# Modulated transformer block with three attention branches and a gated feed-forward layer

A Trainium2 kernel in Tile, and a series of changes to it. Each change is traced through the code, then its result is given.

The kernel runs one block over 256 tokens: modulation vectors, a normalisation, projections, three attention branches with gates, an output projection, and a SwiGLU feed-forward layer. A typical projection weight tile is loaded by the Sync queue into a room chosen by `raw_tile`, split into high and low float32r halves by Scalar and Vector in `halve`, and multiplied by three matmuls in `mm3`. In the feed-forward stages `paired` computes two weight blocks together from sums and differences of tiles, so that fewer products are needed. Named tags of the pool `slot` have one slot each and are handed from stage to stage, while `raw`, `whi`, `wlo`, `acc` and `misc` have four. Semaphores and slot releases follow from the tracked reads and writes, and `prio` and `issue_after` shape the schedule.

## The inputs

The reference program's inputs, by name, type and shape:

~~~text
x: float32 [1, 256, 2048]
c: float32 [1, 2048]
w_ada: float32 [1, 2048, 12288]
b_ada: float32 [1, 12288]
norm1_gain: float32 [1, 2048]
norm2_gain: float32 [1, 2048]
w_in: float32 [1, 2048, 13840]
sb_q_gain: float32 [1, 128]
sb_k_gain: float32 [1, 128]
dil_q_gain: float32 [1, 128]
dil_k_gain: float32 [1, 128]
w_gla_a: float32 [1, 16, 512]
b_gla_a: float32 [1, 512]
gla_out_gain: float32 [1, 256]
w_br_sb: float32 [1, 768, 2048]
w_br_dil: float32 [1, 256, 2048]
w_br_gla: float32 [1, 1024, 2048]
w_out: float32 [1, 2048, 2048]
w_ffn_in: float32 [1, 2048, 11264]
w_ffn_out: float32 [1, 5632, 2048]
~~~

## The kernel

This version passes the check below. Parts that the changes do not touch are left out, as marked.

~~~python
from contextlib import ExitStack, contextmanager, nullcontext
import numpy as np
import concourse.bass as bass
import concourse.tile as tile
from concourse import mybir
from concourse.masks import make_identity
from concourse._compat import with_exitstack
F32 = mybir.dt.float32
F32R = mybir.dt.float32r
U8 = mybir.dt.uint8
AF = mybir.ActivationFunctionType
ALU = mybir.AluOpType
AX = mybir.AxisListType
P = 128
T = 256
NT = T // P
D = 2048
KC = D // P
DFF = 5632
NB = 512
EPS = 1e-6
COL_A = 7680
COL_G = 7696
N_SB = 6
N_DIL = 6
N_GLA = 4
SEG_SHIFT1, SEG_SCALE1, SEG_GATE1, SEG_SHIFT2, SEG_SCALE2, SEG_GATE2 = range(6)
RATE_IN, RATE_MID, RATE_FFN = 0.8, 0.6, 0.4
DEFER = 4
AHEAD = 4000
WARM = (22, 43, 10, 3)
FIN = 13
GROUPS = ((0, 3), (3, 7), (7, 11), (11, 16))
PIECES = ((0, 3), (3, 4), (7, 4), (11, 2), (13, 3))
GLA_LEVELS = (1, 2, 4, 8, 16, 32, 64)
NFF = 11
RANK = 16
ROW_N1, ROW_N2, ROW_SBQ, ROW_SBK, ROW_DILQ, ROW_DILK, ROW_GB, ROW_GG = 16, 32, 48, 49, 50, 51, 52, 56
def shape_constants():
# ... lines 40 to 46 left out
    for window, dil in ((128, 1), (512, 4), (2048, 16)):
        ok = (delta >= 0) & (delta % dil == 0) & (delta <= window)
        dist.append(np.where(ok, delta, 1e30).astype(np.float32))
    dist = np.stack(dist, axis=1)
    masks = []
    for lv in GLA_LEVELS:
        seg = (i[:, None] // (2 * lv)) == (i[None, :] // (2 * lv))
        masks.append(seg & ((i[:, None] // lv) % 2 == 0) & ((i[None, :] // lv) % 2 == 1))
    masks.append(i[:, None] == i[None, :])
    masks = np.stack(masks, axis=1).astype(np.float32)
    return {"k_low": low, "k_causal": causal, "k_dist": dist, "k_lvl": masks}
@with_exitstack
def trunk(ctx: ExitStack, tc: tile.TileContext, I, out):
    nc = tc.nc
    const = ctx.enter_context(tc.tile_pool(name="const", bufs=1))
    slot = ctx.enter_context(tc.tile_pool(name="slot", bufs=1))
    wp = ctx.enter_context(tc.tile_pool(name="wp", bufs=4))
    sp = ctx.enter_context(tc.tile_pool(name="sp", bufs=3))
    psa = ctx.enter_context(tc.tile_pool(name="psa", bufs=4, space=bass.MemoryType.PSUM))
    psm = ctx.enter_context(tc.tile_pool(name="psm", bufs=4, space=bass.MemoryType.PSUM))
    far = ctx.enter_context(tc.tile_pool(name="far", bufs=1, space=bass.MemoryType.DRAM))
    uid = [0]
    def nm(base):
        uid[0] += 1
        return f"{base}_{uid[0]}"
    def S(tag, shape, dtype=F32):
        return slot.tile(shape, dtype, tag=tag, name=nm(tag))
    def small(shape, dtype=F32, bufs=8):
        return sp.tile(shape, dtype, tag="tiny", name=nm("tiny"), bufs=bufs)
    def scr(shape, dtype=F32):
        return sp.tile(shape, dtype, tag="scr", name=nm("scr"))
    def acc_bank(shape=None):
        return psa.tile(shape or [P, NB], F32, tag="acc", name=nm("acc"))
    def misc_bank(shape):
        return psm.tile(shape, F32, tag="misc", name=nm("misc"))
    @contextmanager
    def prio(offset=AHEAD):
        with tc.high_priority(offset=offset):
            start = tc.cur_priority
            yield
            n = tc.cur_priority - start
        tc.cur_priority += n
# ... lines 89 to 92 left out
    def tick(n):
        state["due"] = state.get("due", 0.0) + n
        while state["due"] >= 1.0:
            state["due"] -= 1.0
            for work in (bg, after):
                if work and next(work[0], "end") == "end":
                    work.pop(0)
    def flush():
        while bg or after:
            tick(1)
    def load_weights(src, k0, k1, b, w=NB, spare=(), ahead=True):
        parts = []
        step = (2 * NB) // w
        with prio() if ahead else nullcontext():
            for ka in range(k0, k1, step):
                n = min(step, k1 - ka)
                raw = raw_tile(src, ka, b, n)
                i = len(spare) - (k1 - ka)
                if i >= 0:
                    hi = S(spare[i], [P, step, w], F32R)
                    lo = S(spare[i + 1], [P, step, w], F32R)
                else:
                    hi, lo = halves_room()
                with tc.issue_after(state["casts_after"]) if "casts_after" in state else nullcontext():
                    halve(hi[:, :n, :], lo[:, :n, :], raw[:, :n, :])
                parts += [(hi[:, i, :], lo[:, i, :]) for i in range(n)]
        return parts
    rooms = {"extra": (), "n": 0}
    def raw_tile(src, ka, b, n=2):
        i = rooms["n"] % (4 + len(rooms["extra"]))
        rooms["n"] += 1
        if i < 4:
            raw = wp.tile([P, 2, NB], F32, tag="raw", name=nm("raw"))
        else:
            raw = S(rooms["extra"][i - 4], [P, 2, NB])
        nc.sync.dma_start(raw[:, :n, :], src[b][:, ka : ka + n, :])
        return raw
    def halves_room():
        return [wp.tile([P, 2, NB], F32R, tag=tag, name=nm(tag), bufs=4) for tag in ("whi", "wlo")]
    def halve(hi, lo, raw):
        nc.scalar.copy(hi, raw)
        state["split"] = nc.vector.tensor_tensor(lo, raw, hi.bitcast(F32), op=ALU.subtract)
    def mm3(ps, lh, ll, rh, rl, start, stop, seeded=False):
        nc.tensor.matmul(ps, lh, rh, start=start, stop=False, skip_group_check=seeded)
        nc.tensor.matmul(ps, lh, rl, start=False, stop=False, skip_group_check=seeded)
        state["mm"] = nc.tensor.matmul(ps, ll, rh, start=False, stop=stop, skip_group_check=seeded)
    def block(pss, act, src, k0, k1, b, base=0, w=None, tiles=range(NT), go_on=False, more=False, seeded=False):
        if w is None:
            w = load_weights(src, k0, k1, b)
        for k in range(k0, k1):
            if (k - k0) % 2 == 0 and tiles[-1] == NT - 1:
                tick(state["rate"])
            if k - k0 == DEFER and later:
                with tc.issue_after(state["mm"].ins), prio():
                    later.pop()()
            wh, wl = w[k - k0]
            for t in tiles:
                h, l = act(base + k, t)
                mm3(pss[t], h, l, wh, wl, k == k0 and not go_on, k == k1 - 1 and not more, seeded)
    def split_from_psum(hi, lo, ps):
        nc.scalar.copy(hi, ps)
        nc.vector.tensor_tensor(lo, ps, hi.bitcast(F32), op=ALU.subtract)
    ident = const.tile([P, P], F32, name="ident")
    make_identity(nc, ident)
    made = next(i for i in reversed(nc.cur_bb.bb.instructions) if i.engine == mybir.EngineType.Pool)
    eps_c = const.tile([P, 3], F32, name="eps_c")
    nc.vector.memset(eps_c[:, 2:3], 1.0)
    ones_r = const.tile([P, P], F32R, name="ones_r")
    nc.vector.tensor_copy(ones_r, eps_c[:, 2:3].to_broadcast([P, P]))
# ... lines 162 to 164 left out
    nc.scalar.preload_act_table_set("natural_log_exp_and_others")
    first = prio(40000)
    first.__enter__()
    def by_chunk(name):
        return I[name].rearrange("o (k p) -> (o k) p", p=P)
    crow = S("H7", [P, P])
    nc.sync.dma_start(crow[0:KC, :], by_chunk("c"))
    c_ps = misc_bank([P, KC])
    c_turn = nc.tensor.transpose(c_ps, crow[:KC, :], ident[:KC, :KC])
    csil = const.tile([P, KC], F32, name="csil")
# ... lines 175 to 178 left out
    nc.vector.tensor_mul(csil, ctmp, c_ps)
    first.__exit__(None, None, None)
    rows = S("H6", [P, P])
    brow = S("H5", [P, P])
    vec = const.tile([P, 58], F32, name="vec")
    bada = const.tile([P, 96], F32, name="bada")
    def load_vectors():
        nc.sync.dma_start(rows[16:32, :], by_chunk("norm1_gain"))
        nc.sync.dma_start(brow[0:96, :], by_chunk("b_ada"))
        nc.sync.dma_start(rows[32:48, :], by_chunk("norm2_gain"))
        with tc.issue_after(made):
            for r, name in (
                (ROW_SBQ, "sb_q_gain"),
# ... lines 192 to 199 left out
    def turn_vectors():
        cols_ps = misc_bank([P, 64])
        nc.tensor.transpose(cols_ps[:, :58], rows[:58, :], ident[:58, :58])
        nc.scalar.copy(vec, cols_ps[:, :58])
        bada_ps = misc_bank([P, 96])
        state["row_turn"] = nc.tensor.transpose(bada_ps, brow[:96, :], ident[:96, :96])
        nc.scalar.copy(bada, bada_ps)
    def rsqrt_parts(ss, inv_n, shape):
        v = small(shape)
        nc.vector.tensor_scalar(v, ss, inv_n, EPS, op0=ALU.mult, op1=ALU.add)
        y = small(shape)
        nc.scalar.activation(y, v, AF.Ln)
        nc.scalar.activation(y, y, AF.Exp, scale=-0.5)
        z = small(shape)
        nc.vector.scalar_tensor_tensor(z, y, y, v, op0=ALU.mult, op1=ALU.mult)
        nc.vector.tensor_scalar(z, z, -0.5, 1.5, op0=ALU.mult, op1=ALU.add)
        return y, z
    def rsqrt(ss, inv_n, shape):
        v = small(shape)
        nc.vector.tensor_scalar(v, ss, inv_n, EPS, op0=ALU.mult, op1=ALU.add)
        y = small(shape)
        nc.scalar.activation(y, v, AF.Ln)
        nc.scalar.activation(y, y, AF.Exp, scale=-0.5)
        z = small(shape)
        nc.vector.tensor_mul(z, y, y)
        nc.vector.tensor_mul(z, z, v)
        nc.vector.tensor_scalar(z, z, -0.5, 1.5, op0=ALU.mult, op1=ALU.add)
        nc.vector.tensor_mul(y, y, z)
        return y
    w_ada = I["ada_rest"]
    def ada_mac(acc, raw, k):
        c = csil[:, k : k + 1]
        if k == 0:
            nc.vector.tensor_scalar(acc, raw, c, None, op0=ALU.mult)
        else:
            nc.vector.scalar_tensor_tensor(acc, raw, c, acc, op0=ALU.mult, op1=ALU.add)
    ADA_TAGS = ("T4", "T5", "OS0", "OS1", "OS2", "OD")
    mod1 = const.tile([P, 2, KC], F32, name="mod1")
    def ada_group(k0, k1, tags=ADA_TAGS, between=None):
# ... lines 239 to 242 left out
        for i in range(pieces):
# ... lines 244 to 247 left out
            for k in range(KC):
                with prio():
                    raw = S(tags[count % len(tags)], [P, 2, w])
                    nc.sync.dma_start(raw, I[f"ada_{a}_{m}"][k])
                    with tc.issue_after(state["macs_after"]) if "macs_after" in state else nullcontext():
                        ada_mac(acc, raw, k)
                count += 1
                if k < KC - 1:
                    yield
            if between is not None:
                between()
            with prio():
                c = slice(a - k0, a - k0 + m)
                sums = small([P, 2, m])
# ... lines 262 to 267 left out
    def column_sum(ps, acc):
        return nc.tensor.matmul(ps, acc, ones[:, 0:1], start=True, stop=True)
    def turned_sums(dst, acc, behind=None):
        n = dst.shape[1]
        ps = misc_bank([P, n, P])
        for i in range(n):
            with tc.issue_after(behind) if behind is not None else nullcontext():
                nc.tensor.transpose(ps[:, i, :], acc[:, i * P : (i + 1) * P], ident)
        nc.vector.reduce_sum(dst, ps, axis=AX.X)
    def finish_columns(ps, dst, seg, k0, gain_row=None):
        n = dst.shape[1]
        o = seg * KC + k0
        nc.vector.tensor_tensor(dst, ps, bada[:, o : o + n], op=ALU.add)
        if gain_row is not None:
            g = vec[:, gain_row + k0 : gain_row + k0 + n]
            state["finish"] = nc.vector.scalar_tensor_tensor(dst, dst, 1.0, g, op0=ALU.add, op1=ALU.mult)
    ring = {"tags": ("AR0", "AR1"), "n": 0}
    def araw(shape, dtype=F32):
        ring["n"] += 1
        return S(ring["tags"][ring["n"] % len(ring["tags"])], shape, dtype)
    macs = []
    def mac():
        acc, j, k, raw, done = macs.pop(0)
        with tc.issue_after(state["split"].ins):
            ada_mac(acc[j], raw, k)
        if done is not None:
            after.append(done)
    def ada_segment_steps(acc, seg, done):
        for k in range(KC):
            for j in range(2):
                while len(macs) >= len(ring["tags"]):
                    mac()
                raw = araw([P, 2 * NB])
                c0 = (seg - 2) * D + j * 2 * NB
                with prio():
                    nc.sync.dma_start(raw, w_ada[k * P : (k + 1) * P, c0 : c0 + 2 * NB])
                macs.append((acc, j, k, raw, done if (k, j) == (KC - 1, 1) else None))
                yield
    def last_macs():
        while macs:
            mac()
            yield
    xT = [S(f"T{j}", [P, 4, T]) for j in range(4)]
    xin = [S(f"A{9 + j}", [P, 2, NB]) for j in range(4)]
    def load_x():
        for t in range(NT):
            for hf in range(2):
                nc.sync.dma_start(
                    xin[2 * t + hf].rearrange("p a b -> p (a b)"),
                    I["x"][t * P : (t + 1) * P, hf * 2 * NB : (hf + 1) * 2 * NB],
                )
    def norm1():
# ... lines 320 to 335 left out
        act(z, z, AF.Identity, bias=eps_c[:, 1:2], scale=-0.5)
        diag = S("H3", [P, NT, P])
        for t in range(NT):
            act(col(r, t), col(y, t), AF.Copy, scale=col(z, t))
            act(diag[:, t, :], ident, AF.Copy, scale=col(r, t))
        for j in range(4):
            for t in range(NT):
                ps = misc_bank([P, 4, P])
                for i in range(4):
                    xs = xin[2 * t + j // 2][:, j % 2, i * P : (i + 1) * P]
                    state["turn"] = nc.tensor.matmul(ps[:, i, :], xs, diag[:, t, :], start=True, stop=True)
                state["turned"] = nc.scalar.copy(xT[j][:, :, t * P : (t + 1) * P], ps)
    def keep_warm(n):
        ps = acc_bank()
        for _ in range(n):
            state["warm"] = nc.tensor.matmul(ps, ones_r, wide, start=True, stop=True)
    wide = S("H2", [P, NB], F32R)
    nc.vector.tensor_copy(wide, ones[:, 0:1].to_broadcast([P, NB]))
    hT = ([S(f"H{j}", [P, 4, T], F32R) for j in range(4)], [S(f"H{4 + j}", [P, 4, T], F32R) for j in range(4)])
    def make_h(k, sh, sc, early=False):
        src = xT[k // 4][:, k % 4, :]
        hf = scr([P, T])
        hi = hT[0][k // 4][:, k % 4, :]
        done = nc.scalar.activation(hi, src, AF.Identity, bias=sh, scale=sc)
        state.setdefault("h_first", done)
        state["h_hi"] = done
        if early:
            nc.vector.tensor_scalar(hf, src, sc, sh, op0=ALU.mult, op1=ALU.add)
        else:
            nc.scalar.activation(hf, src, AF.Identity, bias=sh, scale=sc)
        state["h_lo"] = nc.vector.tensor_tensor(hT[1][k // 4][:, k % 4, :], hf, hi.bitcast(F32), op=ALU.subtract)
    def h_at(k, t):
        c = slice(t * P, (t + 1) * P)
        return hT[0][k // 4][:, k % 4, c], hT[1][k // 4][:, k % 4, c]
    w_in = I["w_in"]
    A = [None] * 13
# ... lines 372 to 374 left out
    LAST = len(GROUPS) - 1
    def proj_block(g, b, w=None, carry=False):
# ... lines 377 to 380 left out
        if seeded:
            with prio():
                for t in range(NT):
                    nc.scalar.copy(pss[t], A[b][:, t, :])
            go_on = True
        block(pss, h_at, w_in, k0, k1, b, w=w, go_on=go_on, more=carry, seeded=seeded)
        if carry:
            carried.append(pss)
            return
        with prio():
            first = A[b] is None
            if first:
                A[b] = S(f"A{b}", [P, NT, NB])
            for t in range(NT):
                if first or seeded:
                    nc.scalar.copy(A[b][:, t, :], pss[t])
                else:
                    nc.vector.tensor_add(A[b][:, t, :], A[b][:, t, :], pss[t])
    gains = [None] * len(GROUPS)
    def h_group(g):
        k0, k1 = GROUPS[g]
        sh, sc = gains[g]
        for k in range(k0, k1):
            make_h(k, sh[:, k - k0 : k - k0 + 1], sc[:, k - k0 : k - k0 + 1], g == 0)
    early = []
    def first_group():
        k0, n = GROUPS[0]
        w = n * P
        tags = tuple(f"A{j}" for j in range(9)) + ADA_TAGS
        raws = []
        def load(ks):
            for k in ks:
                raw = S(tags[k % len(tags)], [P, 2, w])
                nc.sync.dma_start(raw, I[f"ada_{k0}_{n}"][k])
                raws.append(raw)
# ... lines 416 to 435 left out
        def last_mac(q):
            return ada_mac(acc[:, :, chunk(q)], raws[KC - 1][:, :, chunk(q)], KC - 1)
# ... lines 438 to 471 left out
    qg_sb = const.tile([P, 2], F32, name="qgains")
# ... lines 473 to 504 left out
    def head(c, t):
        return A[c // 4][:, t, (c % 4) * P : (c % 4 + 1) * P]
    def head2(c):
        return A[c // 4][:, :, (c % 4) * P : (c % 4 + 1) * P]
    def heads(b):
        return A[b].rearrange("p t (h d) -> p t h d", d=P)
# ... lines 511 to 530 left out
    def qk_turn(parts, behind=None):
        for b, h0, h1, gain in parts:
            for h in range(h0, h1, 2):
                ps = misc_bank([P, NT, 2, P])
                for t in range(NT):
                    for i in range(2):
                        with tc.issue_after(behind) if behind is not None else nullcontext():
                            nc.tensor.transpose(ps[:, t, i, :], heads(b)[:, t, h + i, :], ident)
                nc.scalar.activation(heads(b)[:, :, h : h + 2, :], ps, AF.Copy, scale=gain(h))
# ... lines 540 to 550 left out
        def on_diagonal(x):
            d = x.rearrange("p (b c) -> p b c", c=P)[:, 0:3:2, :]
            nc.vector.tensor_mul(d, d, both)
# ... lines 554 to 638 left out
        def at(x, h, t):
            return x[:, h * T + t * P : h * T + (t + 1) * P]
        def scatter_diagonal():
            for t in range(NT):
                ps = misc_bank([P, N_GLA, P])
                for h in range(N_GLA):
                    nc.tensor.matmul(ps[:, h, :], at(kT, h, t), at(qT, h, t), start=True, stop=True)
                nc.vector.copy_predicated(
                    sc_same[:, t * N_GLA : (t + 1) * N_GLA, :],
                    lvl[:, len(GLA_LEVELS), :].unsqueeze(1).to_broadcast([P, N_GLA, P]), ps
                )
# ... lines 650 to 688 left out
        def vh(h, t):
            return A[11 + h // 2][:, t, (h % 2) * T : (h % 2 + 1) * T]
# ... lines 691 to 711 left out
    def dilated():
        qk_turn(dil_parts, state["mm"].ins)
        prob = [S(f"T{j}", [P, 2, W3]) for j in range(3)]
        mx = const.tile([P, NT, N_DIL], F32, name="dmax")
        sm = const.tile([P, NT, N_DIL], F32, name="dsum")
# ... lines 717 to 735 left out
        G = lambda x, g: x[:, :, 2 * g : 2 * g + 2]
# ... lines 737 to 746 left out
    def mixture_rows(prob, sm, lse, den, spans):
        G = lambda x, g: x[:, :, 2 * g : 2 * g + 2]
        coef = const.tile([P, NT, N_DIL], F32, name="dcoef")
        for g in range(3):
            nc.vector.tensor_mul(G(coef, g), G(sm, g), den)
        nc.vector.reciprocal(coef, coef)
        nc.vector.tensor_mul(coef, coef, lse)
        for h in range(N_DIL):
            p = prob[h // 2][:, h % 2, :]
            for t, (a, b) in enumerate(spans):
                nc.vector.tensor_scalar(p[:, a:b], p[:, a:b], coef[:, t, h : h + 1], None, op0=ALU.mult)
    def mixture(prob):
        oT = S("OD", [P, 2, 2, T], F32R)
        for j in range(2):
            o = misc_bank([P, T])
            for g in range(3):
# ... lines 763 to 769 left out
                pT = scr([P, W3])
                nc.scalar.copy(pT, pt)
                nc.tensor.matmul(o, head(cv, 0), pT[:, 0:T], start=g == 0, stop=False)
                nc.tensor.matmul(o[:, P:T], head(cv, 1), pT[:, T:W3], start=False, stop=g == 2)
# ... lines 774 to 776 left out
    def columns(seg, acc):
        for _ in range(4):
            yield
        v = const.tile([P, KC], F32, name=nm("mod2"))
        for i in range(0, KC, 4):
            turned_sums(v[:, i : i + 4], acc[:, i * P : (i + 4) * P], state["mm"].ins)
            yield
        finish_columns(v, v, seg, 0, ROW_N2 if seg == SEG_SCALE2 else None)
        mod2[seg] = v
    def rows_of(name, seg, acc):
        quarters = [a[:, c : c + NB] for a in acc for c in (0, NB)]
        for j, q in enumerate(quarters):
            br = scr([1, NB])
            nc.sync.dma_start(br, I["b_ada"][:, seg * D + j * NB : seg * D + (j + 1) * NB])
            nc.vector.tensor_add(q[0:1, :], q[0:1, :], br)
            yield
        for _ in range(4):
            yield
        for q in quarters:
            ps = misc_bank([P, NB])
            for c in (slice(0, T), slice(T, NB)):
                hl = S("T6", [P, 2, T], F32R)
                hi, lo = hl[:, 0, :], hl[:, 1, :]
                nc.scalar.copy(hi, q[:, c])
                nc.vector.tensor_tensor(lo, q[:, c], hi.bitcast(F32), op=ALU.subtract)
                yield
                yield
                with tc.issue_after(state["mm"].ins):
                    nc.tensor.matmul(ps[:, c], ones_r, hi, start=True, stop=False)
                    nc.tensor.matmul(ps[:, c], ones_r, lo, start=False, stop=True)
            nc.scalar.copy(q, ps)
            yield
        state[name] = quarters
    def halves(acc):
        return [acc[:, : 2 * NB], acc[:, 2 * NB :]]
    def background():
        for seg in (SEG_SHIFT2, SEG_GATE1, SEG_SCALE2):
            if seg == SEG_GATE1:
                acc = [S(f"T{4 + j}", [P, 2 * NB]) for j in range(2)]
                yield from ada_segment_steps(acc, seg, rows_of("gate1", seg, acc))
            else:
                acc = S("ada", [P, D])
                yield from ada_segment_steps(halves(acc), seg, columns(seg, acc))
        yield from last_macs()
    bg.append(background())
    for b in range(0, 3):
        proj_block(LAST, b)
# ... lines 824 to 836 left out
    for j in range(2):
        pss = [acc_bank() for _ in range(NT)]
        block(pss, h_at, w_in, 0, KC, 13 + j)
        r = S(f"A{j}", [P, NT, NB])
        with prio():
            for t in range(NT):
                nc.scalar.copy(r[:, t, :], pss[t])
        rr.append(r)
        if j == 0:
            groups = dilated()
    gtags = (("A2", "A3", "A4"), ("A7", "A8", "T0"))
    gates = {}
    def gate_block(n, br):
        pss = [acc_bank() for _ in range(NT)]
        block(pss, h_at, w_in, 0, KC, 15 + 4 * br + n)
        g = S(gtags[n % 2][br], [P, NT, NB])
        with prio():
            for t in range(NT):
                if n == 0:
                    nc.scalar.copy(g[:, t, :], pss[t])
                else:
                    nc.scalar.activation(g[:, t, :], pss[t], AF.Sigmoid)
        gates[n, br] = g
# ... lines 860 to 876 left out
    for j in range(2):
        hi = S(gtag[0][j], [P, 4, T], F32R)
        lo = S(gtag[1][j], [P, 4, T], F32R)
        for t in range(NT):
# ... lines 881 to 885 left out
            for par in range(2):
                gcol = vec[:, ROW_GG + par : ROW_GG + par + 1]
                src = ps[:, par:4:2, :]
                dh = hi[:, par:4:2, t * P : (t + 1) * P]
                dl = lo[:, par:4:2, t * P : (t + 1) * P]
                nc.scalar.activation(dh, src, AF.Copy, scale=gcol)
                nc.vector.scalar_tensor_tensor(dl, src, gcol, dh.bitcast(F32), op0=ALU.mult, op1=ALU.subtract)
        ogT[0].append(hi)
        ogT[1].append(lo)
    def sb_at(k, t):
        c = slice(t * P, (t + 1) * P)
        return sb_hi[k // 2][:, k % 2, c], sb_lo[k // 2][:, k % 2, c]
    def dil_at(k, t):
        c = slice(t * P, (t + 1) * P)
        return od[:, 0, k, c], od[:, 1, k, c]
    def gla_at(k, t):
        c = slice(t * P, (t + 1) * P)
        return ogT[0][k // 4][:, k % 4, c], ogT[1][k // 4][:, k % 4, c]
    ytags = (("A9", "A10"), ("A0", "A1"), ("T1", "T2"), ("A5", "A6"))
    yT = []
    def transpose_split(src, hi, lo, t):
        ps = misc_bank([P, 4, P])
        for i in range(4):
            nc.tensor.transpose(ps[:, i, :], src[:, i * P : (i + 1) * P], ident)
        c = slice(t * P, (t + 1) * P)
        split_from_psum(hi[:, :, c], lo[:, :, c], ps)
    def y_block(n):
        y = S("T3", [P, NT, NB])
        for br, (src, kc, act) in enumerate(
            ((I["w_br_sb"], 6, sb_at), (I["w_br_dil"], 2, dil_at), (I["w_br_gla"], 8, gla_at))
        ):
            pss = [misc_bank([P, NB]) if br == 1 else acc_bank() for _ in range(NT)]
            block(pss, act, src, 0, kc, n)
            with prio():
                for t in range(NT):
                    g = gates[n, br][:, t, :]
# ... lines 922 to 928 left out
        def turn():
            for t in range(NT):
                transpose_split(y[:, t, :], hi, lo, t)
        later.append(turn)
        yT.append((hi, lo))
    for br in range(3):
        gate_block(1, br)
# ... lines 936 to 944 left out
    def y_at(k, t):
        c = slice(t * P, (t + 1) * P)
        return yT[k // 4][0][:, k % 4, c], yT[k // 4][1][:, k % 4, c]
    while "gate1" not in state:
        tick(1)
    gate1 = state["gate1"]
    x2 = []
    x2ss = const.tile([P, NT, 4], F32, name="x2ss")
    def residual(n, t, ps):
        xr = x2[n][:, t, :]
        tmp = scr([P, NB])
        nc.vector.tensor_mul(tmp, gate1[n], ps)
        nc.vector.tensor_add(xr, xr, tmp)
        junk = scr([P, NB])
        nc.scalar.activation(junk, xr, AF.Square, accum_out=x2ss[:, t, n : n + 1])
        nc.sync.dma_start(x2_far[:, n, t], xr)
    x2_far = far.tile([P, 4, NT, NB], F32, name="x2_far")
    def norm2(t):
# ... lines 963 to 966 left out
        for j in range(KC // 4):
            xs = scr([P, NB])
            nc.vector.tensor_scalar(xs, x2[j][:, t, :], r, r2, op0=ALU.mult, op1=ALU.mult)
            ps = misc_bank([P, 4, P])
            for i in range(4):
# ... lines 972 to 983 left out
            hi = h2[0][j][:, :, c]
            nc.scalar.copy(hi, hf)
            nc.vector.tensor_tensor(h2[1][j][:, :, c], hf, hi.bitcast(F32), op=ALU.subtract)
    for n in range(4):
        xr = S(("A2", "A3", "A4", "A8")[n], [P, NT, NB])
        nc.sync.dma_start(xr, I["x"][:, n * NB : (n + 1) * NB].rearrange("(t p) c -> p t c", p=P))
        x2.append(xr)
    for n in range(3):
        pss = [acc_bank() for _ in range(NT)]
        block(pss, y_at, I["w_out"], 0, KC, n)
        with prio():
            for t in range(NT):
                residual(n, t, pss[t])
    w = load_weights(I["w_out"], 0, KC, 3, spare=("T0", "T3", "OS0", "OS1", "OS2", "OD", "A7", "A11"))
    flush()
    sh2, sc2 = mod2[SEG_SHIFT2], mod2[SEG_SCALE2]
    h2 = ([S(f"H{j}", [P, 4, T], F32R) for j in range(4)], [S(f"H{4 + j}", [P, 4, T], F32R) for j in range(4)])
    for t in range(NT):
        ps = acc_bank()
        block({t: ps}, y_at, None, 0, KC, 0, w=w, tiles=(t,))
        with prio():
            residual(3, t, ps)
            norm2(t)
    def h2_at(k, t):
        c = slice(t * P, (t + 1) * P)
        return h2[0][k // 4][:, k % 4, c], h2[1][k // 4][:, k % 4, c]
# ... lines 1010 to 1012 left out
    def gate2_bg():
        acc = halves(S("ada", [P, D]))
        yield from ada_segment_steps(acc, SEG_GATE2, rows_of("gate2", SEG_GATE2, acc))
        yield from last_macs()
    state["rate"] = RATE_FFN
    ring["tags"] = ("AR0", "AR1", "KC")
    act = []
    act_sums = []
    LATE = {8: ("KC", "AR0"), 9: ("AR1", "A15")}
    def left_sums(tags, scratch, xh, xl):
        hi, lo = (S(tag, [P, 4, 2, P], F32R) for tag in tags)
        full, raw = S(scratch[0], [P, 4, T]), S(scratch[1], [P, 4, 2, P])
        nc.vector.tensor_tensor(full, xh.bitcast(F32), xl.bitcast(F32), op=ALU.add)
        (a0, a1), (b0, b1) = ([full[:, c : c + 2, t * P : (t + 1) * P] for t in range(NT)] for c in (0, 2))
        nc.vector.tensor_tensor(raw[:, 0], a1, b1, op=ALU.add)
        nc.vector.tensor_tensor(raw[:, 1], raw[:, 0], a0, op=ALU.subtract)
        nc.vector.tensor_tensor(raw[:, 2], a0, a1, op=ALU.subtract)
        nc.vector.tensor_tensor(raw[:, 3], b0, raw[:, 1], op=ALU.subtract)
        nc.scalar.copy(hi, raw)
        nc.vector.tensor_tensor(lo, raw, hi.bitcast(F32), op=ALU.subtract)
        return hi, lo
    def paired(act, sums, places, src, b0, b1, p0, p1, k1):
        (c11, c21), (c12, c22) = p0, p1
        n = len(sums)
        side, held = misc_bank([P, NB]), scr([P, NB])
        def halved(raw):
            hi, lo = halves_room()
            halve(hi, lo, raw)
            return hi, lo
        def differ(x, y, tag=None, into=None):
            d = S(tag, [P, 2, NB]) if into is None else into
            nc.vector.tensor_tensor(d, x, y, op=ALU.subtract)
            return d
        with prio():
            raws = [(raw_tile(src, 4 * g, b0), raw_tile(src, 4 * g, b1)) for g in range(n)]
            raws = [r + (raw_tile(src, 4 * g + 2, b0), raw_tile(src, 4 * g + 2, b1)) for g, r in enumerate(raws)]
            first = [halved(r[0]) for r in raws]
            t1 = [differ(r[1], r[0], p[0]) for p, r in zip(places, raws)]
            first += [halved(t) for t in t1]
            t2 = [differ(r[3], t, p[1]) for p, r, t in zip(places, raws, t1)]
            first += [halved(t) for t in t2]
            first += [halved(r[2]) for r in raws]
            first += [halved(differ(r[3], r[1], p[0])) for p, r in zip(places, raws)]
        rest = []
        for q in range(2 * n):
            g, k = q % n, 4 * n + 2 * q
            w = load_weights(src, k, k + 2, b0)
            with prio():
                rest.append((w, halved(raws[g][3] if q < n else differ(raws[g][2], t2[g], into=t2[g]))))
        def add(dst):
            with prio(2 * AHEAD):
                nc.vector.tensor_tensor(dst, c21, held, op=ALU.add)
        def times(ps, left, right, g, start=False):
            hi, lo = right
            for i in range(2):
                h, l = left(g, i)
                mm3(ps, h, l, hi[:, i, :], lo[:, i, :], start and i == 0, i == 1, seeded=True)
        def product(ps, left, start=False):
            for g in range(n):
                times(ps, left, first.pop(0), g, start and g == 0)
        total = lambda q: lambda g, i: (sums[g][0][:, q, i, :], sums[g][1][:, q, i, :])
        part = lambda c, t: lambda g, i: act(4 * g + c + i, t)
        product(c11, part(0, 0), True)
        with prio(2 * AHEAD):
            nc.scalar.copy(c21, c11)
        product(side, total(0), True)
        with prio(2 * AHEAD):
            nc.scalar.copy(held, side)
        product(c21, total(1))
        add(c12)
        product(c11, part(2, 0))
        product(c21, total(2))
        add(c22)
        for q, (w, right) in enumerate(rest):
            k = 4 * n + 2 * q
            block(p0, act, None, k, k + 2, 0, w=w, go_on=True, more=True, seeded=True)
            if q < n:
                times(c12, total(3), right, q)
            else:
                times(c21, part(2, 1), right, q - n)
        block(p0, act, src, 8 * n, k1, b0, go_on=True, seeded=True)
    for i in range(NFF):
        pg = [acc_bank() for _ in range(NT)]
        if i == 0:
            w = load_weights(w_ff, 0, KC, 0, spare=("A12", "KD", "A9", "A10", "A0", "A1", "T1", "T2"))
            for t in range(NT):
                block(pg, h2_at, None, 0, KC, 0, w=w, tiles=(t,))
            bg.append(gate2_bg())
            pu = [acc_bank() for _ in range(NT)]
        else:
            pu = [acc_bank() for _ in range(NT)]
            state["rate"] = (2 if i < 7 else 4) * RATE_FFN
            paired(h2_at, h2_sums, [("A13", "A14")], w_ff, i, NFF + i, pg, pu, KC)
            state["rate"] = 0.0
            if i in LATE:
                assert not macs
                with prio():
                    act_sums.append(left_sums(LATE[i], ("A13", "A14"), *act[i - min(LATE)]))
        sgs = []
        with prio():
            for t in range(NT):
                sg = scr([P, NB])
                nc.scalar.activation(sg, pg[t], AF.Silu)
                sgs.append(sg)
        if i == 0:
            block(pu, h2_at, w_ff, 0, KC, NFF)
            h2_sums = [left_sums(("A2", "A3"), ("A13", "A14"), h2[0][0], h2[1][0])]
            rooms["extra"] = ("A4", "A8")
        else:
            block(pu, h2_at, w_ff, 4, KC, NFF + i, go_on=True, seeded=True)
        hi = S(ftags[2 * i], [P, 4, T], F32R)
        lo = S(ftags[2 * i + 1], [P, 4, T], F32R)
        with prio():
            for t in range(NT):
                nc.vector.tensor_mul(sgs[t], sgs[t], pu[t])
        def turn(sgs=sgs, hi=hi, lo=lo):
            for t in range(NT):
                transpose_split(sgs[t], hi, lo, t)
        later.append(turn)
        act.append((hi, lo))
    rooms["extra"] = ()
    x2 = []
    for n in range(4):
        xr = S(("A2", "A3", "A4", "A8")[n], [P, NT, NB])
        nc.sync.dma_start(xr, x2_far[:, n])
        x2.append(xr)
    def act_at(k, t):
        c = slice(t * P, (t + 1) * P)
        return act[k // 4][0][:, k % 4, c], act[k // 4][1][:, k % 4, c]
    LASTK, LASTC = 4, NB // 2
    def add_out(n, t, ps, a=0, end=NB, base=0, store=True):
        tmp = scr([P, end - a])
        nc.vector.tensor_mul(tmp, gate2[n][:, a:end], ps[:, a - base : end - base])
        xr = x2[n][:, t, a:end]
        nc.vector.tensor_add(xr, xr, tmp)
        if store:
            nc.sync.dma_start(out[t * P : (t + 1) * P, n * NB + a : n * NB + end], xr)
    KF = 4 * NFF
    CUT = KF - 14
    w_fo = I["w_ffn_out"]
    K0 = 4 * len(act_sums)
    for n in range(4):
        if n % 2 == 0:
            rooms["extra"] = ("H4", "H5", "H6", "H7")
            both = [[acc_bank() for _ in range(NT)] for _ in range(2)]
            paired(act_at, act_sums, [("A13", "A14"), ("H2", "H3")], w_fo, n, n + 1, *both, KF)
        pss = both[n % 2]
        if n == 3:
            rooms["extra"] = ()
            block(pss, act_at, w_fo, K0, CUT, n, more=True, go_on=True, seeded=True)
            w = load_weights(w_fo, CUT, KF, n, spare=[f"H{j}" for j in range(2, 8)])
            block(pss, act_at, None, CUT, KF, 0, w=w, tiles=(0,), go_on=True, seeded=True)
            with prio():
                add_out(n, 0, pss[0])
            block(pss, act_at, None, CUT, KF - LASTK, 0, w=w, tiles=(1,), go_on=True, more=True, seeded=True)
            side = acc_bank()
            for cols, ps in ((slice(0, NB - LASTC), pss[1][:, : NB - LASTC]), (slice(NB - LASTC, NB), side[:, :LASTC])):
                for k in range(KF - LASTK, KF):
                    wh, wl = w[k - CUT]
                    h, l = act_at(k, 1)
                    mm3(ps, h, l, wh[:, cols], wl[:, cols], k == KF - LASTK and cols.start > 0, k == KF - 1, seeded=True)
                if cols.start == 0:
                    add_out(n, 1, pss[1], end=NB - LASTC)
                    add_out(n, 1, pss[1], NB - LASTC, store=False)
            add_out(n, 1, side, NB - LASTC, base=NB - LASTC)
        else:
            if n == 1:
                block(pss, act_at, w_fo, K0, KF, n, go_on=True, seeded=True)
            if n == 0:
                flush()
                gate2 = state["gate2"]
            with prio():
                for t in range(NT):
                    add_out(n, t, pss[t])
_INS = ["x", "c", "b_ada", "norm1_gain", "norm2_gain", "sb_q_gain", "sb_k_gain", "dil_q_gain", "dil_k_gain", "w_gla_a",
        "b_gla_a", "gla_out_gain"]
def in_blocks(w, starts):
    k = w.shape[0] // P
    return np.stack([w[:, c : c + NB].reshape(k, P, NB).transpose(1, 0, 2) for c in starts])
def laid_out(w):
    blocks = lambda a: range(0, a.shape[1], NB)
    gates = [COL_G + NB * i for i in range(12)]
    out = {"w_in": in_blocks(w["w_in"], [NB * i for i in range(15)] + gates)}
    out["in_a"] = w["w_in"][:, COL_A : COL_A + RANK].reshape(KC, P, RANK).transpose(1, 0, 2)
    for name in ("w_br_sb", "w_br_dil", "w_br_gla", "w_out", "w_ffn_in", "w_ffn_out"):
        out[name] = in_blocks(w[name], blocks(w[name]))
    ada = w["w_ada"][:, : 2 * D].reshape(KC, P, 2, KC, P)
    for a, m in PIECES:
        out[f"ada_{a}_{m}"] = ada[:, :, :, a : a + m].reshape(KC, P, 2, m * P)
    out["ada_rest"] = w["w_ada"][:, 2 * D :]
    return {name: np.ascontiguousarray(a) for name, a in out.items()}
def kernel(**inputs):
    import concourse.bacc as _bacc
    from concourse.bass_utils import run_bass_kernel_spmd as _run
    nc = _bacc.Bacc("TRN2", target_bir_lowering=False, num_devices=1, dynamic_dma_scratch_size=4096)
    arrays, aps = {}, {}
    for name in _INS:
        a = np.ascontiguousarray(inputs[name])
        if a.ndim == 3:
            a = a.reshape(a.shape[1:])
        arrays[name] = a
    arrays.update(laid_out({n: np.asarray(a).reshape(a.shape[1:]) if np.ndim(a) == 3 else np.asarray(a) for n, a in inputs.items()}))
    arrays.update(shape_constants())
    for name, a in arrays.items():
        aps[name] = nc.dram_tensor(name, a.shape, mybir.dt.from_np(a.dtype), kind="ExternalInput").ap()
    out = nc.dram_tensor("out", (T, D), F32, kind="ExternalOutput").ap()
# ... lines 1219 to 1223 left out
~~~

## The check

Each version is built for the chip and then run in the instruction-level simulator with its race detector on. The run must end, and the outputs must be finite and agree with the reference within bounds. A version can fail by a data race (a PSUM bank conflict among them), a semaphore race, a deadlock, NaN or inf, wrong values, a read of memory that it has not written, or a refusal by the build. The simulator fills memory that was never written with NaN and refuses most reads of bytes that still belong to an earlier tile. Tile gives a tile its slot at its first write; tiles of one tag take their slots in the order in which the code first writes them, while other ready work may be reordered; a deadlock over slots is found when the kernel is built.

## Change 1, to the kernel above

~~~diff
--- before.py
+++ after.py
@@ -131,7 +131,10 @@
         return [wp.tile([P, 2, NB], F32R, tag=tag, name=nm(tag), bufs=4) for tag in ("whi", "wlo")]
     def halve(hi, lo, raw):
         nc.scalar.copy(hi, raw)
-        state["split"] = nc.vector.tensor_tensor(lo, raw, hi.bitcast(F32), op=ALU.subtract)
+        state["split"] = in_order(lo, raw, hi.bitcast(F32), op=ALU.subtract)
+    def in_order(*args, **kw):
+        with tc.issue_after(state["split"].ins) if "ordered" in state else nullcontext():
+            return nc.vector.tensor_tensor(*args, **kw)
     def mm3(ps, lh, ll, rh, rl, start, stop, seeded=False):
         nc.tensor.matmul(ps, lh, rh, start=start, stop=False, skip_group_check=seeded)
         nc.tensor.matmul(ps, lh, rl, start=False, stop=False, skip_group_check=seeded)
@@ -1041,24 +1044,25 @@
             return hi, lo
         def differ(x, y, tag=None, into=None):
             d = S(tag, [P, 2, NB]) if into is None else into
-            nc.vector.tensor_tensor(d, x, y, op=ALU.subtract)
+            state["split"] = in_order(d, x, y, op=ALU.subtract)
             return d
         with prio():
-            raws = [(raw_tile(src, 4 * g, b0), raw_tile(src, 4 * g, b1)) for g in range(n)]
-            raws = [r + (raw_tile(src, 4 * g + 2, b0), raw_tile(src, 4 * g + 2, b1)) for g, r in enumerate(raws)]
-            first = [halved(r[0]) for r in raws]
+            raws = {(c, b, g): raw_tile(src, 4 * g + c, b) for c, b in ((0, b0), (0, b1), (2, b1), (2, b0)) for g in range(n)}
+            raws = [[raws[c, b, g] for c in (0, 2) for b in (b0, b1)] for g in range(n)]
             t1 = [differ(r[1], r[0], p[0]) for p, r in zip(places, raws)]
-            first += [halved(t) for t in t1]
             t2 = [differ(r[3], t, p[1]) for p, r, t in zip(places, raws, t1)]
-            first += [halved(t) for t in t2]
-            first += [halved(r[2]) for r in raws]
-            first += [halved(differ(r[3], r[1], p[0])) for p, r in zip(places, raws)]
+            first = [halved(r[0]) for r in raws] + [halved(t) for t in t1]
+            t3 = [differ(r[3], r[1], p[0]) for p, r in zip(places, raws)]
+            first += [halved(t) for t in t2] + [halved(r[2]) for r in raws] + [halved(t) for t in t3]
         rest = []
         for q in range(2 * n):
             g, k = q % n, 4 * n + 2 * q
+            if q < n:
+                with prio():
+                    differ(raws[g][2], t2[g], into=t2[g])
             w = load_weights(src, k, k + 2, b0)
             with prio():
-                rest.append((w, halved(raws[g][3] if q < n else differ(raws[g][2], t2[g], into=t2[g]))))
+                rest.append((w, halved(raws[g][3] if q < n else t2[g])))
         def add(dst):
             with prio(2 * AHEAD):
                 nc.vector.tensor_tensor(dst, c21, held, op=ALU.add)
@@ -1118,6 +1122,7 @@
             block(pu, h2_at, w_ff, 0, KC, NFF)
             h2_sums = [left_sums(("A2", "A3"), ("A13", "A14"), h2[0][0], h2[1][0])]
             rooms["extra"] = ("A4", "A8")
+            state["ordered"] = True
         else:
             block(pu, h2_at, w_ff, 4, KC, NFF + i, go_on=True, seeded=True)
         hi = S(ftags[2 * i], [P, 4, T], F32R)
@@ -1130,10 +1135,9 @@
                 transpose_split(sgs[t], hi, lo, t)
         later.append(turn)
         act.append((hi, lo))
-    rooms["extra"] = ()
     x2 = []
     for n in range(4):
-        xr = S(("A2", "A3", "A4", "A8")[n], [P, NT, NB])
+        xr = S(f"H{4 + n}", [P, NT, NB])
         nc.sync.dma_start(xr, x2_far[:, n])
         x2.append(xr)
     def act_at(k, t):
@@ -1153,9 +1157,9 @@
     K0 = 4 * len(act_sums)
     for n in range(4):
         if n % 2 == 0:
-            rooms["extra"] = ("H4", "H5", "H6", "H7")
+            rooms["extra"] = ("A4", "A8", "H2", "H3")[: 2 + n]
             both = [[acc_bank() for _ in range(NT)] for _ in range(2)]
-            paired(act_at, act_sums, [("A13", "A14"), ("H2", "H3")], w_fo, n, n + 1, *both, KF)
+            paired(act_at, act_sums, [("A13", "A14"), ("A2", "A3")], w_fo, n, n + 1, *both, KF)
         pss = both[n % 2]
         if n == 3:
             rooms["extra"] = ()
@@ -1181,9 +1185,16 @@
             if n == 0:
                 flush()
                 gate2 = state["gate2"]
+                with prio():
+                    for t in range(NT):
+                        add_out(n, t, pss[t])
+                continue
+            kept = S("H4", [P, NT, NB])
             with prio():
                 for t in range(NT):
-                    add_out(n, t, pss[t])
+                    nc.scalar.copy(kept[:, t, :], pss[t])
+            for t in range(NT):
+                add_out(n, t, kept[:, t, :])
 _INS = ["x", "c", "b_ada", "norm1_gain", "norm2_gain", "sb_q_gain", "sb_k_gain", "dil_q_gain", "dil_k_gain", "w_gla_a",
         "b_gla_a", "gla_out_gain"]
 def in_blocks(w, starts):
~~~

The change chains Vector subtractions through `in_order`, reorders `paired`'s loads and differences, moves the reloaded `x2` to `H4`–`H7`, reassigns room and place tags, and copies later results through `kept`. Two things are to be checked: whether each `t3` gets its `places` slot at its point in the chain, and whether the tiles that hold `H2`–`H7` are released before `load_weights` fills its `spare` tags at `n == 3`.

At the output stage `t1` is written to `A13` and `A2`; its readers are `t2` and `halved(t)`. The chain holds `t1`, `t2`, two halvings of `r[0]`, two of `t1`, and then `differ(r[3], r[1], p[0])`. Those four halvings fit the four `whi` and four `wlo` slots. The operands `r[1]` and `r[3]` are loads three to six, inside the six rooms of `n == 0`. Every reader that frees a `t3` slot is thus earlier in the chain.

At `n == 3` `load_weights` runs from 30 to 44 with six spares. `i = len(spare) - (k1 - ka)` gives 0, 2 and 4 for `ka` of 38, 40 and 42, so the last pair is `H6`, `H7`. Halving frees the raw tiles in `H2` and `H3`; `add_out` for `n` of 0 to 2 frees `H4`, `H5`, `H6`.

`H7` holds `x2[3]`, read only by `add_out(n, ...)` at `n == 3`. Its first call needs `pss[0]`, whose products at `k` = 42 and 43 read the `lo` meant for `H7`. So `lo` waits for `x2[3]`, `x2[3]` for `add_out`, and `add_out` for `lo`: a deadlock.

Verdict: it deadlocks.

Result: the version deadlocked.

~~~text
DeadlockException: Deadlock detected!
Tile H7_2784_13201 (needed by I-13203, InstTensorTensor from kernel.py::137) is waiting for a slot of tag 'H7' of pool 'slot' (bufs=1); all of that tag's slots are held by H7_2462_11586.
If the tiles on a line above must be live at the same time, raise bufs= for their tag or give some of them another tag.
  line 1230, in kernel: with tile.TileContext(nc) as tc:
~~~

## Change 2, to the kernel above

~~~diff
--- before.py
+++ after.py
@@ -1130,12 +1130,6 @@
                 transpose_split(sgs[t], hi, lo, t)
         later.append(turn)
         act.append((hi, lo))
-    rooms["extra"] = ()
-    x2 = []
-    for n in range(4):
-        xr = S(("A2", "A3", "A4", "A8")[n], [P, NT, NB])
-        nc.sync.dma_start(xr, x2_far[:, n])
-        x2.append(xr)
     def act_at(k, t):
         c = slice(t * P, (t + 1) * P)
         return act[k // 4][0][:, k % 4, c], act[k // 4][1][:, k % 4, c]
~~~

The change removes the reset of `rooms["extra"]` and the second building of `x2`, including its reload from `x2_far`, after the feed-forward input loop. Two things are to be checked: whether the `x2` tiles that `add_out` reads still own `A2`, `A3`, `A4` and `A8` at that point, and whether `rooms["extra"]` names only usable tags at each later call of `raw_tile`.

`add_out` reads `x2[n][:, t, a:end]`. With the second list gone, `x2` is the list built before the `w_out` loop, in `A2`, `A3`, `A4` and `A8`, one slot each. A slot is freed after the last accessor of its tile, which is now `add_out`. Yet at `i == 0` `left_sums(("A2", "A3"), ...)` must write a new `A2` tile with `nc.scalar.copy(hi, raw)`.

That `hi` enters `product(side, total(0), True)` at `i == 1`; the result goes through `held` into `pu`, and so into `act[1]`. `act[1]` supplies chunks 4 to 7 of the first output `paired`, which fills the banks that `add_out(0, ...)` reads. So `A2` waits for `add_out(0, ...)`, which waits for `act[1]`, which waits for `A2`: a deadlock.

After the loop `rooms["extra"]` stays `("A4", "A8")`, and no `raw_tile` call comes before it is set to `H4`–`H7`, so the lost reset does nothing. Inside the loop those two rooms are owned by `x2[2]` and `x2[3]`, a second circle, but `left_sums` at `i == 0` stands ahead of the first load into them.

Verdict: it deadlocks.

Result: the version deadlocked.

~~~text
DeadlockException: Deadlock detected!
Tile AR1_1749_8174 (needed by I-8175, InstDMACopy from kernel.py::303) is waiting for a slot of tag 'AR1' of pool 'slot' (bufs=1); all of that tag's slots are held by AR1_1707_7985.
Tile KC_1762_8237 (needed by I-8238, InstDMACopy from kernel.py::303) is waiting for a slot of tag 'KC' of pool 'slot' (bufs=1); all of that tag's slots are held by KC_1708_8011.
Tile AR0_1763_8252 (needed by I-8253, InstDMACopy from kernel.py::303) is waiting for a slot of tag 'AR0' of pool 'slot' (bufs=1); all of that tag's slots are held by AR0_1709_8049.
Tile A4_1723_8086 (needed by I-8087, InstDMACopy from kernel.py::128) is waiting for a slot of tag 'A4' of pool 'slot' (bufs=1); all of that tag's slots are held by A4_1486_6956.
[cut]
~~~

## Change 3, to the kernel above

~~~diff
--- before.py
+++ after.py
@@ -1130,10 +1130,9 @@
                 transpose_split(sgs[t], hi, lo, t)
         later.append(turn)
         act.append((hi, lo))
-    rooms["extra"] = ()
     x2 = []
     for n in range(4):
-        xr = S(("A2", "A3", "A4", "A8")[n], [P, NT, NB])
+        xr = S(f"H{4 + n}", [P, NT, NB])
         nc.sync.dma_start(xr, x2_far[:, n])
         x2.append(xr)
     def act_at(k, t):
@@ -1153,14 +1152,14 @@
     K0 = 4 * len(act_sums)
     for n in range(4):
         if n % 2 == 0:
-            rooms["extra"] = ("H4", "H5", "H6", "H7")
+            rooms["extra"] = ("A4", "A8", "H2", "H3")[: 2 + n]
             both = [[acc_bank() for _ in range(NT)] for _ in range(2)]
-            paired(act_at, act_sums, [("A13", "A14"), ("H2", "H3")], w_fo, n, n + 1, *both, KF)
+            paired(act_at, act_sums, [("A13", "A14"), ("A2", "A3")], w_fo, n, n + 1, *both, KF)
         pss = both[n % 2]
         if n == 3:
             rooms["extra"] = ()
             block(pss, act_at, w_fo, K0, CUT, n, more=True, go_on=True, seeded=True)
-            w = load_weights(w_fo, CUT, KF, n, spare=[f"H{j}" for j in range(2, 8)])
+            w = load_weights(w_fo, CUT, KF, n, spare=("H2", "H3", "H4", "H5", "A2", "A3"))
             block(pss, act_at, None, CUT, KF, 0, w=w, tiles=(0,), go_on=True, seeded=True)
             with prio():
                 add_out(n, 0, pss[0])
~~~

The change reloads `x2` into `H4`–`H7`, drops a reset of `rooms["extra"]`, and gives the output stage `A4`, `A8`, `H2`, `H3` as rooms, `A2`, `A3` as places, and a new `spare` list. Two things are to be checked: whether `paired`'s eight raw tiles can pass through six rooms at `n == 0`, and whether each `spare` slot is released before the last `load_weights` needs it.

Loads seven and eight, `raws[1][2]` and `raws[1][3]`, can go once loads one and two are freed. `raws[0][0]` is read by its halving and `t1[0]`. `raws[0][1]` is read by `t1[0]` and by `differ(r[3], r[1], p[0])`, which needs load six and `A13` after `t2[0]` and the halving of `t1[0]`. None of these needs load seven or eight, nor more than three `whi` and `wlo` slots. `x2` lies in `H4`–`H7`, so at this stage `A4` and `A8` hold only raw tiles. A load in `rest` that follows `raws[0][2]` needs `differ(raws[g][2], t2[g], into=t2[g])`, which nothing makes wait for that load, so it may run first.

For `ka` of 38, 40 and 42 the spares are `H2`, `H3`, then `H4`, `H5`, then `A2`, `A3`. `H2` and `H3` held raw tiles, freed by halving. `x2[0]` and `x2[1]` leave `H4` and `H5` after `add_out` at `n` of 0 and 1. `A2` and `A3` held differences, last read by halvings of the `n == 2` call. `x2[3]` stays in `H7`, which nothing requests.

Verdict: it passes the check.

Result: the version passed the check.

## Change 4, to the kernel above

~~~diff
--- before.py
+++ after.py
@@ -1153,9 +1153,9 @@
     K0 = 4 * len(act_sums)
     for n in range(4):
         if n % 2 == 0:
-            rooms["extra"] = ("H4", "H5", "H6", "H7")
+            rooms["extra"] = ("A4", "A8", "H2", "H3")[: 2 + n]
             both = [[acc_bank() for _ in range(NT)] for _ in range(2)]
-            paired(act_at, act_sums, [("A13", "A14"), ("H2", "H3")], w_fo, n, n + 1, *both, KF)
+            paired(act_at, act_sums, [("A13", "A14"), ("A2", "A3")], w_fo, n, n + 1, *both, KF)
         pss = both[n % 2]
         if n == 3:
             rooms["extra"] = ()
~~~

The change gives the output stage's `paired` calls `A4`, `A8` and, at `n == 2`, also `H2`, `H3` as extra raw rooms, and `A2`, `A3` as the second pair of places. Two things are to be checked: whether six rooms suffice for `paired`'s eight raw tiles at `n == 0`, and whether the `x2` tiles leave `A2`, `A3`, `A4` and `A8` before `paired` must write there.

Eight tiles go through six rooms: four `raw` slots, `A4` and `A8`. The seventh and eighth can go once `raws[0][0]` and `raws[0][1]` are freed, whose readers are a halving, `t1[0]` and `differ(r[3], r[1], p[0])`; these need only the first six tiles. The count is enough, and eight consecutive indices modulo six reach every room, so `A4` and `A8` each take a tile.

`x2` was reloaded into `("A2", "A3", "A4", "A8")[n]`, so `x2[2]` owns `A4` and `x2[3]` owns `A8`. Their readers are `add_out` at `n` of 2 and 3, on banks of the second `both` and, at `n == 3`, also on `side`. `acc` has four banks, all held by the first `both`. One of them is `c21`, which sums products of `t2`, `t3` and the in-place difference, hence of all eight raw tiles.

So the load into `A4` waits for `x2[2]`, `add_out` at `n == 2` waits for the banks, and `c21` waits for the load: a deadlock. `t1[1]` meets `x2[0]` in `A2` likewise, but the loads stand ahead of every difference.

Verdict: it deadlocks.

Result: the version deadlocked.

~~~text
DeadlockException: Deadlock detected!
Tile A4_2472_11600 (needed by I-11601, InstDMACopy from kernel.py::128) is waiting for a slot of tag 'A4' of pool 'slot' (bufs=1); all of that tag's slots are held by A4_2461_11584.
Tile A8_2473_11602 (needed by I-11603, InstDMACopy from kernel.py::128) is waiting for a slot of tag 'A8' of pool 'slot' (bufs=1); all of that tag's slots are held by A8_2462_11586.
Tile H2_2688_12704 (needed by I-12705, InstDMACopy from kernel.py::128) is waiting for a slot of tag 'H2' of pool 'slot' (bufs=1); all of that tag's slots are held by H2_2636_12462.
Tile H3_2691_12710 (needed by I-12711, InstDMACopy from kernel.py::128) is waiting for a slot of tag 'H3' of pool 'slot' (bufs=1); all of that tag's slots are held by H3_2637_12464.
[cut]
~~~

## Change 5, on top of change 3

~~~diff
--- before.py
+++ after.py
@@ -131,7 +131,10 @@
         return [wp.tile([P, 2, NB], F32R, tag=tag, name=nm(tag), bufs=4) for tag in ("whi", "wlo")]
     def halve(hi, lo, raw):
         nc.scalar.copy(hi, raw)
-        state["split"] = nc.vector.tensor_tensor(lo, raw, hi.bitcast(F32), op=ALU.subtract)
+        state["split"] = in_order(lo, raw, hi.bitcast(F32), op=ALU.subtract)
+    def in_order(*args, **kw):
+        with tc.issue_after(state["split"].ins) if "ordered" in state else nullcontext():
+            return nc.vector.tensor_tensor(*args, **kw)
     def mm3(ps, lh, ll, rh, rl, start, stop, seeded=False):
         nc.tensor.matmul(ps, lh, rh, start=start, stop=False, skip_group_check=seeded)
         nc.tensor.matmul(ps, lh, rl, start=False, stop=False, skip_group_check=seeded)
@@ -1056,9 +1059,12 @@
         rest = []
         for q in range(2 * n):
             g, k = q % n, 4 * n + 2 * q
+            if q < n:
+                with prio():
+                    differ(raws[g][2], t2[g], into=t2[g])
             w = load_weights(src, k, k + 2, b0)
             with prio():
-                rest.append((w, halved(raws[g][3] if q < n else differ(raws[g][2], t2[g], into=t2[g]))))
+                rest.append((w, halved(raws[g][3] if q < n else t2[g])))
         def add(dst):
             with prio(2 * AHEAD):
                 nc.vector.tensor_tensor(dst, c21, held, op=ALU.add)
@@ -1118,6 +1124,7 @@
             block(pu, h2_at, w_ff, 0, KC, NFF)
             h2_sums = [left_sums(("A2", "A3"), ("A13", "A14"), h2[0][0], h2[1][0])]
             rooms["extra"] = ("A4", "A8")
+            state["ordered"] = True
         else:
             block(pu, h2_at, w_ff, 4, KC, NFF + i, go_on=True, seeded=True)
         hi = S(ftags[2 * i], [P, 4, T], F32R)
@@ -1180,9 +1187,16 @@
             if n == 0:
                 flush()
                 gate2 = state["gate2"]
+                with prio():
+                    for t in range(NT):
+                        add_out(n, t, pss[t])
+                continue
+            kept = S("H4", [P, NT, NB])
             with prio():
                 for t in range(NT):
-                    add_out(n, t, pss[t])
+                    nc.scalar.copy(kept[:, t, :], pss[t])
+            for t in range(NT):
+                add_out(n, t, kept[:, t, :])
 _INS = ["x", "c", "b_ada", "norm1_gain", "norm2_gain", "sb_q_gain", "sb_k_gain", "dil_q_gain", "dil_k_gain", "w_gla_a",
         "b_gla_a", "gla_out_gain"]
 def in_blocks(w, starts):
~~~

The change chains the subtractions of `halve` through `in_order`, issues the in-place difference into `t2` before the first `load_weights` calls of `rest`, and copies results through `kept` for `n` of 1 and 2. Two things are to be checked: whether every `halve` can get its operands and slots in chain order, and whether `H4` is free of `x2[0]` and earlier `kept` readers at each reuse.

`in_order` links only the `lo` subtractions of `halve`; `differ` stays outside. At `n == 0` the chain runs `raws[g][0]`, `t1`, `t2`, `raws[g][2]`, `t3`, then `rest`, and the matmuls consume the halves in that order, so four `whi` and four `wlo` slots keep turning. With six rooms loads seven and eight can go once `raws[0][0]` and `raws[0][1]` are freed; `differ(r[3], r[1], p[0])` for `g` = 0 waits, beyond its operands (loads two and six), only for `t2[0]` and the third halving. The loads of `rest` can go once, in turn, `raws[1][0]`, `raws[1][1]`, `raws[0][2]` and `raws[0][3]` are freed. The third needs `differ(raws[g][2], t2[g], into=t2[g])`, unchained and already placed at `q` = 0; for the fourth the halving of `raws[0][3]`, also at `q` = 0, is enough. Each release precedes its reuse.

`x2[0]` in `H4` is last read by `add_out` at `n == 0`. `kept` at `n == 1` is read by `add_out(n, t, kept[:, t, :])` and then freed for `kept` at `n == 2`, whose readers use `x2[2]` in `H6`. The spare `H4` at `n == 3` follows those readers, none of which needs weights of `n == 3`.

Verdict: it passes the check.

Result: the version passed the check.

## Change 6, on top of change 5

~~~diff
--- before.py
+++ after.py
@@ -1044,18 +1044,23 @@
             return hi, lo
         def differ(x, y, tag=None, into=None):
             d = S(tag, [P, 2, NB]) if into is None else into
-            nc.vector.tensor_tensor(d, x, y, op=ALU.subtract)
+            state["split"] = in_order(d, x, y, op=ALU.subtract)
             return d
         with prio():
-            raws = [(raw_tile(src, 4 * g, b0), raw_tile(src, 4 * g, b1)) for g in range(n)]
-            raws = [r + (raw_tile(src, 4 * g + 2, b0), raw_tile(src, 4 * g + 2, b1)) for g, r in enumerate(raws)]
+            raws = {(c, b, g): raw_tile(src, 4 * g + c, b) for c, b in ((0, b0), (0, b1), (2, b0), (2, b1)) for g in range(n)}
+            raws = [[raws[c, b, g] for c in (0, 2) for b in (b0, b1)] for g in range(n)]
+            t1 = [differ(r[1], r[0], p[0]) for p, r in zip(places, raws)]
             first = [halved(r[0]) for r in raws]
-            t1 = [differ(r[1], r[0], p[0]) for p, r in zip(places, raws)]
-            first += [halved(t) for t in t1]
-            t2 = [differ(r[3], t, p[1]) for p, r, t in zip(places, raws, t1)]
+            t2 = []
+            for p, r, t in zip(places, raws, t1):
+                first.append(halved(t))
+                t2.append(differ(r[3], t, p[1]))
             first += [halved(t) for t in t2]
-            first += [halved(r[2]) for r in raws]
-            first += [halved(differ(r[3], r[1], p[0])) for p, r in zip(places, raws)]
+            t3 = []
+            for p, r in zip(places, raws):
+                first.append(halved(r[2]))
+                t3.append(differ(r[3], r[1], p[0]))
+            first += [halved(t) for t in t3]
         rest = []
         for q in range(2 * n):
             g, k = q % n, 4 * n + 2 * q
@@ -1159,9 +1164,9 @@
     K0 = 4 * len(act_sums)
     for n in range(4):
         if n % 2 == 0:
-            rooms["extra"] = ("A4", "A8", "H2", "H3")[: 2 + n]
+            rooms["extra"] = ("H4", "H5", "H6", "H7")
             both = [[acc_bank() for _ in range(NT)] for _ in range(2)]
-            paired(act_at, act_sums, [("A13", "A14"), ("A2", "A3")], w_fo, n, n + 1, *both, KF)
+            paired(act_at, act_sums, [("A13", "A14"), ("H2", "H3")], w_fo, n, n + 1, *both, KF)
         pss = both[n % 2]
         if n == 3:
             rooms["extra"] = ()
~~~

The change adds `differ` to the `in_order` chain, reorders `paired`'s raw loads and interleaves its halvings and differences, and sets the output rooms to `H4`–`H7` and the second places to `H2`, `H3`. Two things are to be checked: whether every subtraction can get its operands and slots in chain order, and whether the `x2` tiles release `H4`–`H7` before `raw_tile` must fill those rooms.

In `paired` the chain holds `t1`, the halvings of `r[0]`, then for each `g` the halving of `t1` and `t2`, then the halvings of `t2`. After these come the halving of `r[2]` and `t3` for each `g`. `t3` takes `p[0]` after the readers of `t1`, all earlier in the chain. At the output stage the loads of `rest` follow `raws[g][0]` and `raws[g][1]`, last read by `t1`, halvings and `t3`. The chain order closes no circle.

`rooms["extra"]` now gives eight rooms, and eight consecutive indices take each once, so at `n == 0` `H4` to `H7` must each receive a raw tile. But `xr = S(f"H{4 + n}", [P, NT, NB])`, earlier in the code, placed `x2[0]` to `x2[3]` there, one slot per tag.

`x2[0]` is freed by `add_out(n, t, pss[t])` at `n == 0`. For `t` = 1 that reads `c21`, which sums products of `t2`, `t3` and the in-place difference, hence of all eight raw tiles. So the load into `H4` waits for `x2[0]`, `x2[0]` for `add_out`, and `add_out` for that load. `H5` to `H7` wait on still later `add_out` calls: a deadlock.

Verdict: it deadlocks.

Result: the version deadlocked.

~~~text
DeadlockException: Deadlock detected!
Tile H4_2476_11608 (needed by I-11609, InstDMACopy from kernel.py::128) is waiting for a slot of tag 'H4' of pool 'slot' (bufs=1); all of that tag's slots are held by H4_2459_11580.
Tile H5_2469_11594 (needed by I-11595, InstDMACopy from kernel.py::128) is waiting for a slot of tag 'H5' of pool 'slot' (bufs=1); all of that tag's slots are held by H5_2460_11582.
Tile raw_2518_11694 (needed by I-11695, InstDMACopy from kernel.py::128) is waiting for a slot of tag 'raw' of pool 'wp' (bufs=4); all of that tag's slots are held by raw_2472_11600, raw_2473_11602, raw_2474_11604, raw_2475_11606.
Tile H6_2470_11596 (needed by I-11597, InstDMACopy from kernel.py::128) is waiting for a slot of tag 'H6' of pool 'slot' (bufs=1); all of that tag's slots are held by H6_2461_11584.
[cut]
~~~
